# A change to a kernel

A Trainium2 kernel in raw Bass. Each change is traced through the code before it is run; then its result is given, and at the end why.

## The inputs

From the reference program:

~~~python
D_MODEL = 1024
BATCH = 1
SEQ = 256
DEPTH = 2
GRID_W = 64
CTX_LEN = 256
EPS = 1e-6
F_FLOOR = 1e-20
N_MOD = 6
HG_WIDTH = 512
HG_HEADS = 4
HG_DIM = HG_WIDTH // HG_HEADS
CHUNK = 16
SC_WIDTH = 512
SC_HALF = SC_WIDTH // 2
CONV_W = 3
IN_COLS = 5 * HG_WIDTH + 3 * SC_WIDTH
SPLITS = tuple(HG_WIDTH * i for i in range(1, 6)) + (5 * HG_WIDTH + SC_WIDTH, 5 * HG_WIDTH + 2 * SC_WIDTH)
PEER_HEADS = 8
PEER_QDIM = 256
PEER_HALF = PEER_QDIM // 2
N_KEYS = 128
N_EXPERTS = N_KEYS * N_KEYS
PEER_TOPK = 16
PEER_BLOCK = 128
DEPTH_2 = 4
N_MIXERS = 3
N_META = 16
NORM_EPS = 1e-6
FOX_HEADS = 16
FOX_HEAD_DIM = D_MODEL // FOX_HEADS
FOX_Q_BLOCK = 128
FOX_IN = 4 * D_MODEL + FOX_HEADS
GLA_HEADS = 4
GLA_DK = D_MODEL // 2 // GLA_HEADS
GLA_DV = D_MODEL // GLA_HEADS
GLA_GATE_RANK = 16
GLA_GATE_NORMALIZER = 16.0
GLA_CHUNK = 64
GLA_QK = GLA_HEADS * GLA_DK
GLA_V = GLA_HEADS * GLA_DV
GLA_IN = 2 * GLA_QK + 2 * GLA_V + GLA_GATE_RANK
GDN_HEADS = 8
GDN_DK = 128
GDN_DV = 128
def setup_inputs(seed=0):
    out = dict(first_inputs(seed))
    for name, value in second_inputs(seed + 1).items():
        if name != "x":
            out[name + "_2"] = value
    return out
def setup_inputs(seed=0):
    import zlib
    import numpy as np
    out = dict(_drawn_inputs(seed))
    spreads = {}
    factors = {'ctx': 2.673,
     'c_ctx': 3.692,
     'fox_q_gain_2': 8.0,
     'fox_k_gain_2': 8.0,
     'gla_o_gain_2': 4.93,
     'gdn_o_gain_2': 7.38}
    for name, (base, spread) in spreads.items():
        noise = np.random.default_rng([zlib.crc32(name.encode()), seed]).standard_normal(out[name].shape)
        drawn = base * np.exp(spread * noise) if base else spread * noise
        out[name] = __import__('jax').numpy.asarray(drawn.astype(out[name].dtype))
    for name, factor in factors.items():
        out[name] = (out[name] * factor).astype(out[name].dtype)
    return out
~~~

## The kernel

This version passes the check below. Parts that the changes do not touch are left out, as marked.

~~~python
import numpy as np
from collections import namedtuple
from contextlib import ExitStack, contextmanager
import concourse.bass as bass
from concourse import mybir
from concourse.alu_op_type import AluOpType as ALU
F32 = mybir.dt.float32
F32R = mybir.dt.float32r
I32 = mybir.dt.int32
U32 = mybir.dt.uint32
ACT = mybir.ActivationFunctionType
AX = mybir.AxisListType.X
# ... lines 13 to 16 left out
SEQ = 256
# ... lines 18 to 33 left out
KF = D_FF // P
# ... lines 35 to 59 left out
def constants():
# ... lines 61 to 70 left out
    put("pick2", sum((i[:, None] == np.arange(FOX_HEADS)[None, :] + r) for r in (0, 32, 64, 96)))
# ... lines 72 to 82 left out
    both[:, LEVELS - 1] += both[:, LEVELS]
    put("fwd", fwd.reshape(P, -1))
    put("iota", np.arange(TOPK)[None, :])
    return c, both.reshape(P, -1)
class Program:
    def __init__(self, nc):
        self.nc, self.stages, self.used, self.done, self.signals = nc, 0, 0, 0, []
@contextmanager
def stage(k, name, signals):
    k.stages += 1
# ... lines 93 to 99 stand in the diff
    if old:
        k.nc.clear_and_free_semaphores(old)
    else:
        k.nc.all_engine_barrier()
def sbuf(k, es, name, shape, dtype=F32):
# ... lines 105 to 118 left out
def plan_weights(a):
    units = []
    def chunks(w, order):
        for c in order:
            units.append((w[c], w.shape[-1]))
    for l in range(DEPTH):
        chunks(a.w_in[l], (*range(4, 12), *range(4), *range(12, 32)))
        if l == 0:
            for m in range(MOD_FIRST, DEPTH * 48):
                units.append((a.w_mod[m // 48][m % 48], D))
        chunks(a.w_out[l], range(8))
        chunks(a.peer_wq[l], range(16))
    for i in range(4):
# ... lines 132 to 140 left out
        for c in range(KD):
            for k0 in range(0, KF, KD):
                n = min(KD, KF - k0) * P
                units.append((a.w_down_2[i][c][:, k0 * P:k0 * P + n], n))
    return units
def load_unit(k, sp, u):
    if u < len(k.units):
        src, n = k.units[u]
        sp.dma_start(k.ring[:, u % RING, 0:n], src).then_inc(k.landed[u % RING], 16)
class Norm:
    signals = "squares added sum logged root scaled shifted"
    def __init__(self, k, x, T, gain, shift, out, scaled=False):
        self.k, self.x, self.T, self.gain, self.shift, self.out, self.scaled = k, x, T, gain, shift, out, scaled
# ... lines 154 to 159 left out
    def done(self, s):
        return s.scaled if self.shift is None else s.shifted
    def act_square(self, act, s, c):
        act.activation(self.sq[:, c, :], self.x[:, c, :], ACT.Square).then_inc(s.squares, 1)
# ... lines 164 to 166 left out
    def act_root(self, act, s):
        act.wait_ge(s.sum, 1)
        act.activation(self.rstd[:, :], self.bank, ACT.Ln, scale=1.0 / D, bias=self.k.eps[:, 0:1]).then_inc(s.logged, 1)
        act.wait_ge(s.logged, 1)
        act.activation(self.rstd[:, :], self.rstd[:, :], ACT.Exp, scale=-0.5).then_inc(s.root, 1)
    def act_shift(self, act, s, c):
        if self.shift is not None:
            if not self.scaled:
                act.wait_ge(s.scaled, c + 1)
# ... lines 176 to 178 left out
            last.then_inc(s.shifted, 1)
    def pe_sum(self, pe, s):
        pe.wait_ge(s.added, KD - 1)
        pe.matmul(self.bank, self.k.ones, self.total[:, :], start=True, stop=True).then_inc(s.sum, 1)
    def dve_add(self, dve, s):
        for c in range(1, KD):
            dve.wait_ge(s.squares, c + 1)
            if c > 1:
                dve.wait_ge(s.added, c - 1)
            dve.tensor_tensor(self.total[:, :], self.sq[:, 0, :] if c == 1 else self.total[:, :], self.sq[:, c, :],
                              ALU.add).then_inc(s.added, 1)
    def dve_scale(self, dve, s, c):
        if c == 0:
            dve.wait_ge(s.root, 1)
        if self.shift is not None:
# ... lines 194 to 198 left out
        last.then_inc(s.scaled, 1)
def rms_norm(k, name, x, T, gain, out, sp_side):
    norm = Norm(k, x, T, gain, None, out)
    with ExitStack() as es, stage(k, name, norm.signals + " loaded") as (block, s):
# ... lines 203 to 220 left out
class Steps:
# ... lines 222 to 224 left out
    def run(self, evicted):
        for _ in range(2):
            if self.need is not None and self.need <= evicted:
                self.need = next(self.program, None)
    def finish(self):
        while self.need is not None:
# ... lines 231 to 237 left out
def stream(k, name, outs, x, evict, signals="", gain=None, norm=None, split_x=None, ahead=True, tables=False,
           pe_side=nothing, act_side=nothing, dve_side=nothing, tail=3, pool_side=None, sp_side=None, sp_end=None):
    first, n_units = k.used, sum(o[0] for o in outs)
    k.used += n_units
    k.done += n_units
    made_from, k.made = k.made, min(len(k.units), k.used + (SPLIT - 1 if ahead else 0))
# ... lines 244 to 246 left out
    KT, T = x.shape[1], x.shape[2]
# ... lines 248 to 253 left out
    for u in range(n_units):
        here = []
        while gone < len(outs) and last_unit[gone] <= u and len(here) < 2 and (gain is None or u >= LAG):
            here.append(gone)
            gone += 1
        evictions.append(here)
        evicted.append(gone)
    evictions[-1] += range(gone, len(outs))
    before = lambda u: evicted[u - 1] if u > 0 else 0
    def width(u):
        return k.units[u][1]
    with ExitStack() as es, stage(k, name, "x_high x_low took squares added sum logged root scaled shifted " + signals) as (block, s):
        if split_x is None:
            high, low = (sbuf(k, es, n, [P, KT, T], F32R) for n in ("x_high", "x_low"))
        else:
            high, low = split_x
        if gain is not None:
            sq = k.H[:, :, 0:T]
            total = sbuf(k, es, "total", [P, T])
            total_bank = k.bank[SIDE_BANKS[1]][:, 0:T]
        rooted = norm is not None and not norm.scaled
        together = 3 if norm is not None else 1
# ... lines 276 to 278 left out
        def _(sp):
            if sp_side is not None:
# ... lines 281 to 284 left out
            if sp_end is not None:
                sp_end(sp, s)
        if pool_side is not None:
            @block.gpsimd
            def _(pool):
                pool_side(pool, s)
        @block.tensor
        def _(pe):
# ... lines 293 to 297 left out
            elif norm is not None:
                fill(k, pe, 10, 0)
            elif split_x is None:
                fill(k, pe, 4, 0)
            for u, (c, j) in enumerate(unit_of):
# ... lines 303 to 309 left out
                if u == 0 and together > 1:
                    for v in range(1, together):
                        pe.wait_ge(k.low_made, count(first + v))
                    for t in range(KD):
                        pe.wait_ge(s.x_low, t + 1)
                        ends = []
                        for v in range(together):
                            slot = (first + v) % SPLIT
                            for n_pass, (w, xx) in enumerate(((k.w_high, high), (k.w_high, low), (k.w_low, high))):
# ... lines 319 to 324 left out
                for i in range(min(KD, KT - j * KD)):
                    t = j * KD + i
                    if u == 0 and split_x is None:
                        pe.wait_ge(s.x_low, t + 1)
                    cols = slice(i * m, (i + 1) * m)
                    for n_pass, (w, xx) in enumerate(((k.w_high, high), (k.w_high, low), (k.w_low, high))):
# ... lines 331 to 333 left out
                if gain is not None and u == 2:
                    pe.wait_ge(s.added, KD - 1)
                    pe.matmul(total_bank, k.ones, total[:, :], start=True, stop=True).then_inc(s.sum, 1)
                if u == LAG:
                    if gain is not None or rooted:
                        pe.wait_ge(s.logged, 1)
# ... lines 340 to 342 left out
            if steps is not None:
# ... lines 344 to 474 left out
        rows = sbuf(k, es, "rows", [P, 2, 4 * P])
# ... lines 476 to 575 left out
class Modulation:
# ... lines 577 to 586 left out
        self.rows = sbuf(self.k, es, "rows", [P, 3 * P])
# ... lines 588 to 600 left out
    def turned(self, half):
# ... lines 602 to 644 left out
        for l, which in ((0, 1), (1, 0), (1, 1)):
# ... lines 646 to 650 left out
class HgrnSide:
    signals = "turned side_took sig gated fed logs order summed"
    def __init__(self, k, l, values, z, sums, low, gate):
        self.k, self.l, self.values, self.z, self.sums, self.low, self.gate = k, l, values, z, sums, low, gate
# ... lines 655 to 664 left out
    def act(self, act, s):
        k, l, z, sums, low = self.k, self.l, self.z, self.sums, self.low
        def gates(n):
            upper, lower = k.upper[:, l, n:n + 1], k.lower[:, l, n:n + 1]
# ... lines 669 to 678 left out
        def turned(c):
# ... lines 680 to 706 left out
    def dve(self, dve, s):
        k, sums, low = self.k, self.sums, self.low
        order = Order(dve, s.order)
# ... lines 710 to 741 left out
def hgrn_attention(k, q, key, bc, att, mod=None):
# ... lines 743 to 752 left out
    with ExitStack() as es, stage(k, "attend", "logged keyed minused neighbours apart decayed scaled scored copied took") as (block, s):
# ... lines 754 to 778 left out
        def _(act):
# ... lines 780 to 804 left out
            act.activation(grow(1), grow(1), ACT.Exp).then_inc(s.decayed, 1)
# ... lines 806 to 810 left out
            last.then_inc(s.decayed, 1)
# ... lines 812 to 821 left out
            last.then_inc(s.decayed, 1)
# ... lines 823 to 825 left out
        def _(dve):
            def factors(n):
                m = levels[n]
                if n >= 3:
                    dve.wait_ge(s.scored, n - 1)
                dve.wait_ge(s.decayed, n)
                dve.tensor_tensor(qh[:, n % 2, :, :], q, grow(m), ALU.mult).then_inc(s.scaled, 1)
            def take(m):
                dve.wait_ge(s.scored, at[m] + 1)
# ... lines 835 to 840 left out
            def differences(m):
# ... lines 842 to 845 left out
                last.then_inc(s.apart, 1)
# ... lines 847 to 853 left out
            dve.tensor_tensor(kh(0), key[:, 0, :, :], key[:, 1, :, :], ALU.add).then_inc(s.scaled, 1)
            dve.wait_ge(s.logged, 1)
# ... lines 856 to 862 left out
            for n in range(2, NS):
                factors(n)
                if levels[n - 1] == 2:
                    dve.wait_ge(s.copied, 1)
# ... lines 867 to 872 left out
        def _(pe):
            for n, m in enumerate(levels):
                pe.wait_ge(s.scaled, n + 1)
                if m in copied_before:
                    pe.wait_ge(s.copied, copied_before[m])
# ... lines 878 to 890 left out
                        else:
                            last = pe.matmul(bank[:, h * P:(h + 1) * P], keys, queries[:, t * P:(t + 1) * P], start=True, stop=True)
                last.then_inc(s.scored, 1)
                if mod:
                    mod.pe_group(pe, share[n])
def hgrn_outputs(k, s0, q, gate, key, bc, att, from_state, out, conv, mod=None):
    share = mod.share(4 if from_state else 2) if mod else ()
    early, late = (share[:2], share[2:]) if from_state else (share[:0], share)
    with ExitStack() as es, stage(k, "outputs", "grown fed mixed squares sums logged root order conv") as (block, s):
        if from_state:
            conv.place(es)
        grow = sbuf(k, es, "grow", [P, 2, HG_HEADS, SEQ])
        sq = sbuf(k, es, "sq", [P, HG_HEADS * SEQ])
        rstd = sbuf(k, es, "rstd", [P, HG_HEADS * SEQ])
        if mod:
            @block.sync
            def _(sp):
                mod.sp(sp, share)
        @block.gpsimd
        def _(pool):
            if from_state:
                conv.run(pool, s)
            conv.give(pool, s, from_state)
        @block.vector
        def _(dve):
            order = Order(dve, s.order)
            if from_state:
                for d in range(2):
                    dve.wait_ge(s.grown, d + 1)
                    dve.tensor_tensor(grow[:, d, :, :], grow[:, d, :, :], q, ALU.mult).then_inc(s.fed, 1)
            dve.wait_ge(s.root, 1)
# ... lines 922 to 929 left out
        def _(act):
            if from_state:
                act.activation(grow[:, 0, :, :], bc[:, 0, :, :], ACT.Exp).then_inc(s.grown, 1)
                for h in range(HG_HEADS):
                    last = act.activation(grow[:, 1, h, :], bc[:, 1, h, :], ACT.Exp, bias=k.back_total[:, h:h + 1])
                last.then_inc(s.grown, 1)
            act.wait_ge(s.mixed, 1)
            for h in range(HG_HEADS):
                last = act.activation(sq[:, SEQ * h:SEQ * (h + 1)], k.bank[h][:, 0:SEQ], ACT.Square)
            last.then_inc(s.squares, 1)
            act.wait_ge(s.sums, 1)
            for n in range(2):
                last = act.activation(rstd[:, 512 * n:512 * (n + 1)], k.bank[4 + n][:, :], ACT.Ln, scale=1.0 / P, bias=k.eps[:, 0:1])
            last.then_inc(s.logged, 1)
            act.wait_ge(s.logged, 1)
            act.activation(rstd[:, :], rstd[:, :], ACT.Exp, scale=-0.5).then_inc(s.root, 1)
# ... lines 946 to 948 left out
        def _(pe):
# ... lines 950 to 956 left out
            if from_state:
                fill(k, pe, 4, BANKS - 3)
                for d in range(2):
                    pe.wait_ge(s.fed, d + 1)
                    for h in range(HG_HEADS):
                        last = mix(k.state[:, d, h, :], grow[:, d, h, :], h, False, d == 1)
            last.then_inc(s.mixed, 1)
            for g in late:
                mod.pe_group(pe, g)
            pe.wait_ge(s.squares, 1)
            for n in range(2):
                last = pe.matmul(k.bank[4 + n][:, :], k.ones, sq[:, 512 * n:512 * (n + 1)], start=True, stop=True)
            last.then_inc(s.sums, 1)
            if mod:
                mod.pe_turn(pe, 1 if from_state else 0)
            pe.wait_ge(s.logged, 1)
            fill(k, pe, 15, BANKS - 3)
def hgrn_states(k, s0, key, bc, mod=None, conv=None):
    share = mod.share(4) if mod else ()
    early, late = share[:2], share[2:]
    with ExitStack() as es, stage(k, "states", "grown fed turned took summed conv") as (block, s):
        dec = sbuf(k, es, "dec", [P, 2, HG_HEADS, SEQ])
        turned = sbuf(k, es, "turned", [P, 2, 2, HG_HEADS, P])
        if conv:
            @block.gpsimd
            def _(pool):
                conv.run(pool, s)
        @block.scalar
        def _(act):
            for h in range(HG_HEADS):
                act.activation(dec[:, 0, h, :], bc[:, 0, h, :], ACT.Exp, scale=-1.0, bias=bc[:, 0, h, SEQ - 1:SEQ])
            act.activation(dec[:, 1, :, :], bc[:, 1, :, :], ACT.Exp, scale=-1.0).then_inc(s.grown, 1)
# ... lines 989 to 993 left out
        def _(dve):
            dve.wait_ge(s.grown, 1)
            dve.tensor_tensor(dec[:, :, :, :], dec[:, :, :, :], key[:, :, :, :], ALU.mult).then_inc(s.fed, 1)
            for n in range(4):
                dve.wait_ge(s.turned, n + 1)
                dve.tensor_copy(turned[:, n // 2, n % 2, :, :],
                                k.bank[n][:, :].rearrange("p (h d) -> p h d", h=HG_HEADS)).then_inc(s.took, 1)
            dve.wait_ge(s.summed, 1)
# ... lines 1002 to 1004 left out
        def _(pe):
# ... lines 1006 to 1009 left out
            pe.wait_ge(s.fed, 1)
            for n in range(4):
# ... lines 1012 to 1014 left out
                last.then_inc(s.turned, 1)
# ... lines 1016 to 1018 left out
            for d in range(2):
                for h in range(HG_HEADS):
                    for i in range(2):
                        last = pe.matmul(k.bank[4 + d][:, h * P:(h + 1) * P], turned[:, i, d, h, :],
                                         k.v[:, s0 // P + i, h * P:(h + 1) * P], start=(i == 0), stop=(i == 1))
            last.then_inc(s.summed, 1)
class ShortConv:
# ... lines 1026 to 1031 left out
    def run(self, pool, s):
        u, y, product = self.u, self.y, self.product
        order = Order(pool, s.conv)
# ... lines 1035 to 1050 left out
    def give(self, pool, s, from_state):
        if from_state:
            pool.wait_ge(s.grown, 2)
# ... lines 1054 to 1063 left out
def token_mixer_1(k, l, norm):
    with ExitStack() as es:
        proj = sbuf(k, es, "proj", [P, 28, TWO])
        H = k.H
# ... lines 1068 to 1081 left out
        for n, s0 in enumerate((0, SEQ)):
# ... lines 1083 to 1085 left out
            with ExitStack() as inner:
# ... lines 1087 to 1091 left out
                conv = ShortConv(k, l, n == 1, part(16), part(20), part(24), H[:, 4:8, s0:s0 + SEQ])
# ... lines 1093 to 1112 left out
        self.lowest = sbuf(k, es, "lowest", [P, 4])
# ... lines 1114 to 1191 left out
def peer(k, a, l, tiles, norm):
    H = k.H
    with ExitStack() as es:
# ... lines 1195 to 1197 left out
        with ExitStack() as inner:
# ... lines 1199 to 1218 left out
            stream(k, "peer_wq", [(1, P, 0, T)] * (2 * PEER_HEADS), H[:, :, T0:T0 + T],
                   lambda dve, c, bank, s: dve.tensor_copy(qr[:, c, :], bank[:, 0:T]), norm=norm, ahead=False,
                   signals="keys scored scores step spread chosen", pe_side=pe_side, act_side=act_side, dve_side=dve_side, sp_side=sp_side)
        hT = sbuf(k, es, "hT", [P, len(tiles), D])
        peer_experts(k, a, l, tiles, qr, hT, choice)
def peer_experts(k, a, l, tiles, qr, hT, choice):
# ... lines 1225 to 1230 left out
    with ExitStack() as es, stage(k, "experts", slots + " hturned hrows scored took step chosen spread grown weights dotted "
                                  "gelu weighed diag summed out_rows turned added") as (block, s):
        landed = [s.landed0, s.landed1, s.landed2, s.landed3, s.landed4, s.landed5, s.landed6, s.landed7]
        rows = sbuf(k, es, "rows", [P, SLOTS - 2, 2 * D])
# ... lines 1235 to 1243 left out
        keys, scores, expert, top, lowest = choice.keys, choice.scores, choice.expert, choice.top, choice.lowest
# ... lines 1245 to 1416 left out
def project_residual_2(k, name, x, n_units=1, split_x=None, t0=0, out=None):
    T = T2 - t0
# ... lines 1419 to 1445 left out
def head_norms(k, name, sets, ones, width, mean=True, gated=None):
    chunks = [(x, c) for x, _ in sets for c in range(KD)]
    with ExitStack() as es, stage(k, name, "squares summed logged root normed") as (block, s):
# ... lines 1449 to 1472 left out
        def _(dve):
            for n in range(0, len(chunks), 2):
                dve.wait_ge(s.root, n // 2 + 1)
                x, c = chunks[n]
                dve.scalar_tensor_tensor(out=x[:, c:c + 2, :], in0=x[:, c:c + 2, :], scalar=sets[n // KD][1], in1=rstd[:, n:n + 2, :],
                                         op0=ALU.mult, op1=ALU.mult).then_inc(s.normed, 1)
            if gated is not None:
                out, gate = gated
                dve.wait_ge(s.normed, len(chunks) // 2)
                dve.tensor_tensor(out, sets[0][0], gate, ALU.mult)
def fox(k, a, j, gain):
    H = k.H
    with ExitStack() as es:
# ... lines 1486 to 1490 left out
        with ExitStack() as inner:
# ... lines 1492 to 1496 left out
            normed = [(q[:, c, :], k.qgain[:, 0:1]) for c in range(KD)] + [(kk[:, c, :], gk) for c in range(KD)]
            NN = len(normed)
            side_bank = lambda n: k.bank[SIDE_BANKS[n % 2]][:, 0:T2]
            turn_pe, turn_act = turn_values(k, values, v, 1 + NN, NN)
            def evict(dve, c, bank, s, root):
                if c == 0:
                    return dve.tensor_tensor(f[:, 0, :], bank[0:FOX_HEADS, 0:T2], root[0:FOX_HEADS, :], ALU.mult)
                c -= 1
                return dve.tensor_tensor((q, kk, values, gate)[c // KD][:, c % KD, :], bank[:, 0:T2], root[:, :], ALU.mult)
# ... lines 1506 to 1513 left out
            def act_side(act, s):
# ... lines 1515 to 1520 left out
                for n in range(NN + 3):
                    yield n + 2
                    if n < NN:
# ... lines 1524 to 1526 left out
                        act.activation(sq[:, n % 3, :], normed[n][0], ACT.Square).then_inc(s.head_squares, 1)
                    if 2 <= n < NN + 2:
                        act.wait_ge(s.head_summed, n - 1)
                        if n >= 6:
                            act.wait_ge(s.normed, n - 5)
# ... lines 1532 to 1541 left out
            def dve_side(dve, s):
# ... lines 1543 to 1553 left out
                for n in range(NN):
                    yield n + 7
                    dve.wait_ge(s.head_root, n + 1)
                    part, g = normed[n]
                    dve.scalar_tensor_tensor(out=part, in0=part, scalar=g, in1=rstd[:, n % 4, :], op0=ALU.mult, op1=ALU.mult).then_inc(s.normed, 1)
            stream(k, "fox_in", [(1, FOX_HEADS, 0, T2)] + [(1, P, 0, T2)] * 32, k.Y[:, :, :], evict, gain=gain, tables=True, tail=10,
                   signals="order absd expd lned head_squares head_summed head_root normed side_took turned",
# ... lines 1561 to 1563 left out
    project_residual_2(k, "fox_out", H[:, :, t0:T2], t0=t0)
def fox_attention(k, q, kk, v, gate, f):
    H = k.H
    steps = []
    for g in range(4):
        steps += [("last", g), ("pair", 2 * g), ("pair", 2 * g + 1)]
    NS = len(steps)
    rows_of = [1 if kind == "last" else 2 for kind, _ in steps]
    rows_to = [sum(rows_of[:n]) for n in range(NS + 1)]
    with ExitStack() as es, stage(k, "attention", "cleared ends_high ends_low high low rows scored lowest exped rcp normed turned copied mixed gated") as (block, s):
        q_high, q_low = (sbuf(k, es, n, [P, KD, 2 * P], F32R) for n in ("q_high", "q_low"))
        end_high, end_low = (sbuf(k, es, n, [P, KD, P], F32R) for n in ("end_high", "end_low"))
        k_high, k_low = (sbuf(k, es, n, [P, KD, T2], F32R) for n in ("k_high", "k_low"))
        c_rows = sbuf(k, es, "c_rows", [P, T2], F32R)
        pick = sbuf(k, es, "pick", [P, FOX_HEADS], F32R)
        pick_last = sbuf(k, es, "pick_last", [P, 4 * P], F32R)
        pr = sbuf(k, es, "pr", [P, 3, 2, 384])
        pT = sbuf(k, es, "pT", [P, 2, 2, 384])
# ... lines 1582 to 1598 left out
        def _(pool):
            for ap in (end_high, end_low):
                pool.tensor_copy(ap[:, :, :], k.causal[:, 0:P].unsqueeze(1).broadcast_to([P, KD, P])).then_inc(s.cleared, 1)
            pool.tensor_copy(c_rows[:, :], k.causal[:, 0:1].broadcast_to([P, T2])).then_inc(s.cleared, 1)
            pool.tensor_copy(pick_last[:, :], k.causal[:, 0:1].broadcast_to([P, 4 * P])).then_inc(s.cleared, 1)
        def score(pe, n):
            kind, h = steps[n]
            if n >= 2:
                pe.wait_ge(s.lowest, rows_to[n - 1])
            if kind == "last":
                bank = score_bank(n, 0)
                pe.wait_ge(s.low, 4 * (h + 1))
                if n == 0:
                    pe.wait_ge(s.ends_low, 4)
# ... lines 1613 to 1617 left out
                pe.matmul(bank[:, 0:T2], pick_last[:, h * P:(h + 1) * P], c_rows[:, :], start=False, stop=True).then_inc(s.scored, 1)
# ... lines 1619 to 1626 left out
            last.then_inc(s.scored, 1)
        def turn(pe, n):
            kind, h = steps[n]
            if n >= 1:
                pe.wait_ge(s.copied, rows_to[n])
            for r in range(rows_of[n]):
                pe.wait_ge(s.normed, rows_to[n] + r + 1)
# ... lines 1634 to 1636 left out
                last.then_inc(s.turned, 1)
        def mix(pe, n):
# ... lines 1639 to 1641 left out
            pe.wait_ge(s.copied, rows_to[n + 1])
            if pair >= 2:
                pe.wait_ge(s.gated, pair - 1)
# ... lines 1645 to 1656 left out
            last.then_inc(s.mixed, 1)
        @block.tensor
        def _(pe):
            fill(k, pe, 20, BANKS - 1)
            pe.wait_ge(s.cleared, 4)
# ... lines 1662 to 1762 left out
def gla(k, a, gain):
    H = k.H
    NH = 4
    with ExitStack() as es:
# ... lines 1767 to 1770 left out
        low = sbuf(k, es, "low", [16, T2])
# ... lines 1772 to 1775 left out
        with ExitStack() as inner:
# ... lines 1777 to 1790 left out
            def pool_side(pool, s):
                pool.memset(att[:, :, :, :], 0.0)
            def pe_side(pe, s):
                for h in range(NH):
# ... lines 1795 to 1798 left out
                    pe.matmul(side_bank(h), alpha[:, h * P:(h + 1) * P], low[:, :], start=True, stop=True).then_inc(s.made, 1)
# ... lines 1800 to 1836 left out
            stream(k, "gla_in", [(1, 16, 0, T2)] + [(1, P, 0, T2)] * 24, k.Y[:, :, :], evict, gain=gain, tables=True, tail=10,
                   signals="made biased order ready expd lned side_took turned",
                   pe_side=pe_side, act_side=act_side, dve_side=dve_side, pool_side=pool_side)
        gla_attention(k, q, kk, b, att)
        with ExitStack() as es2, stage(k, "gla_mix", "mixed dve_took squares summed logged root") as (block, s):
# ... lines 1842 to 1844 left out
            def _(pe):
                fill(k, pe, 4, BANKS - 1)
                for c in range(KD):
# ... lines 1848 to 1851 left out
                    last.then_inc(s.mixed, 1)
                pe.wait_ge(s.squares, KD)
                pe.wait_ge(s.dve_took, KD)
# ... lines 1855 to 1857 left out
                last.then_inc(s.summed, 1)
                fill(k, pe, 18, BANKS - 1)
            @block.scalar
            def _(act):
                for c in range(KD):
                    act.wait_ge(s.mixed, c + 1)
                    act.activation(sq[:, c, :], k.bank[c][:, 0:T2], ACT.Square).then_inc(s.squares, 1)
                act.wait_ge(s.summed, 1)
                for h in range(NH):
                    last = act.activation(rstd[:, h, :], k.bank[h][:, 0:T2], ACT.Ln, scale=1.0 / (2 * P), bias=k.eps[:, 0:1])
                last.then_inc(s.logged, 1)
                act.wait_ge(s.logged, 1)
                act.activation(rstd[:, :, :], rstd[:, :, :], ACT.Exp, scale=-0.5).then_inc(s.root, 1)
            @block.vector
            def _(dve):
                gain = k.small("gla_o_gain_2")
                for c in range(KD):
                    dve.wait_ge(s.squares, c + 1)
                    dve.scalar_tensor_tensor(out=o[:, c, :], in0=k.bank[c][:, 0:T2], scalar=gain[:, c % 2:c % 2 + 1],
                                             in1=r[:, c, :], op0=ALU.mult, op1=ALU.mult).then_inc(s.dve_took, 1)
                dve.wait_ge(s.dve_took, KD)
                dve.wait_ge(s.root, 1)
                for c in range(KD):
                    dve.tensor_tensor(H[:, c, 0:T2], o[:, c, :], rstd[:, c // 2, :], ALU.mult)
    project_residual_2(k, "gla_out", H[:, :, 0:T2])
def gla_attention(k, q, kk, b, att):
    NH = 4
    whole, full_tiles = T2, 2 * P
    steps = [("diag", 0)] + [("level", l) for l in range(LEVELS)] + [("cross", 0), ("cross", 1)]
    with ExitStack() as es, stage(k, "gla_attend", "apart decayed scaled scored took order") as (block, s):
        dif = sbuf(k, es, "dif", [P, 2, NH, T2])
        kh = sbuf(k, es, "kh", [P, 2, NH, T2])
        qh = sbuf(k, es, "qh", [P, 2, NH, T2])
        def spans(kind, l):
            if kind == "level":
                m = 1 << l
                n = whole if 2 * m <= META else full_tiles
                view = lambda ap, side: halves(ap[:, :, 0:n], m, side)
# ... lines 1896 to 1908 left out
        def _(pool):
            for j in range(1, len(steps)):
                view, middle, near, far = spans(*steps[j])
                if j >= 3:
                    pool.wait_ge(s.scaled, j - 1)
                out = dif[:, j % 2, :, :]
                pool.tensor_tensor(view(out, 0), middle(b[:, :, :]).broadcast_to(near), view(b[:, :, :], 0), ALU.subtract)
                pool.tensor_tensor(view(out, 1), view(b[:, :, :], 1), middle(b[:, :, :]).broadcast_to(far), ALU.subtract).then_inc(s.apart, 1)
        @block.scalar
        def _(act):
            for j in range(1, len(steps)):
                view, *_ = spans(*steps[j])
                act.wait_ge(s.apart, j)
# ... lines 1922 to 1924 left out
                last.then_inc(s.decayed, 1)
        @block.vector
        def _(dve):
            order = Order(dve, s.order)
            def factors(j):
                if j >= 2:
                    dve.wait_ge(s.scored, j - 1)
                ks, qs = kh[:, j % 2, :, :], qh[:, j % 2, :, :]
                if j == 0:
                    dve.tensor_copy(ks, kk[:, :, :])
                    dve.tensor_copy(qs, q[:, :, :]).then_inc(s.scaled, 1)
                    return
                view, *_ = spans(*steps[j])
                dve.wait_ge(s.decayed, j)
                d = dif[:, j % 2, :, :]
                dve.tensor_tensor(view(ks, 0), view(kk[:, :, :], 0), view(d, 0), ALU.mult)
                dve.tensor_tensor(view(qs, 1), view(q[:, :, :], 1), view(d, 1), ALU.mult).then_inc(s.scaled, 1)
            def take(j):
                kind, l = steps[j]
                dve.wait_ge(s.scored, j + 1)
# ... lines 1945 to 1954 left out
            def take_diag():
                dve.wait_ge(s.scored, 1)
# ... lines 1957 to 1970 left out
        def _(pe):
            for j in range(len(steps)):
                pe.wait_ge(s.scaled, j + 1)
# ... lines 1974 to 1980 left out
                last.then_inc(s.scored, 1)
            fill(k, pe, 5, 3)
def gdn(k, a, gain):
    H = k.H
    NH = GDN_HEADS
    with ExitStack() as es:
        qkv = sbuf(k, es, "qkv", [P, 24, T2])
        gate = sbuf(k, es, "gate", [P, NH, T2])
        rows = sbuf(k, es, "rows", [NH, 7, T2])
        with ExitStack() as es1:
# ... lines 1991 to 2002 left out
            def dve_side(dve, s):
                def normed(n):
# ... lines 2005 to 2025 left out
                for j in range(12):
                    yield 2 * j + 5
                    for back in (1, 2, 3):
                        if back == 1:
                            dve.wait_ge(s.last_tap, j + 1)
                        else:
                            dve.wait_ge(s.tap, 2 * j + back - 1)
# ... lines 2033 to 2035 left out
                        last.then_inc(s.tap if back < 3 else s.convolved, 1)
# ... lines 2037 to 2045 left out
            def act_side(act, s):
# ... lines 2047 to 2054 left out
                def squares(j):
# ... lines 2056 to 2058 left out
                def root(n):
                    if n < total_qk:
                        act.wait_ge(s.head_summed, n + 1)
                        if n >= 8:
                            act.wait_ge(s.normed, (n - 8) // 2 + 1)
# ... lines 2064 to 2073 left out
                for j in range(10):
# ... lines 2075 to 2079 left out
                    if j >= 3:
                        yield 2 * j + 5
                        squares(j - 3)
                yield 23
                squares(NH - 1)
                load_tables(act)
                for n in range(total_qk + 1):
                    yield 24 + n // 2
                    root(n)
# ... lines 2089 to 2100 left out
            stream(k, "gdn_in", [(1, NH, 0, T2)] * 2 + [(1, P, 0, T2)] * 32, k.Y[:, :, :], evict, gain=gain, tables=True, tail=10,
                   signals="order ready expd lned tap last_tap convolved silued head_squares head_summed head_root normed side_took",
                   pe_side=pe_side, act_side=act_side, dve_side=dve_side)
        o = sbuf(k, es, "o", [P, NH, T2])
        with ExitStack() as es2:
            A, U, X, XT = (sbuf(k, es2, n, [P, NH, T2]) for n in ("A", "U", "X", "XT"))
# ... lines 2107 to 2111 left out
            gdn_prepare(k, qkv, rows, A, U, X, XT, qg, last_decay, column, kT, vT, o)
            gdn_inverse(k, U, X, XT, o)
            pairs = lambda ap: ap[:, :, :].rearrange("p h t -> p (h t)")[:, 0:2 * D].rearrange("p (i h d) -> p i h d", i=2, h=NH)
            gdn_steps(k, qkv, A, XT, qg, last_decay, column, kT, vT, gate, o, pairs(X)[:, 0], pairs(X)[:, 1], pairs(U))
        head_norms(k, "o_norm", [(o[:, :, :], k.small("gdn_o_gain_2")[:, 0:1])], k.ones, P, gated=(H[:, :, 0:T2], gate[:, :, :]))
# ... lines 2117 to 2119 left out
def gdn_prepare(k, qkv, rows, A, U, X, XT, qg, last_decay, column, kT, vT, grow):
    NH = GDN_HEADS
    q, kk, v = (qkv[:, c * NH:(c + 1) * NH, :] for c in range(3))
    jobs = [(what, i, g) for i in range(3) for what, g in (("fade", 0), ("both", 0), ("fade", 1), ("both", 1), ("grow", 0), ("grow", 1),
                                                           ("kq", 0), ("kq", 1), ("kk", 0), ("kk", 1), ("kT", 0), ("kT", 1), ("vT", 0), ("vT", 1))]
    halves_of = (slice(0, 64), slice(64, P))
    on_act = [what in ("fade", "both", "grow") for what, _, _ in jobs]
    count = lambda j, what: sum(w == what for w, _, _ in jobs[:j + 1])
    four = lambda ap, g: ap[:, 4 * g:4 * g + 4, :]
    with ExitStack() as es, stage(k, "gdn_prepare", "high low cleared columns coled rowed eyes filled act_took dve_took") as (block, s):
        sums = sbuf(k, es, "sums", [P, 2, T2], F32R)
        pick, minus = (sbuf(k, es, n, [P, NH], F32R) for n in ("pick", "minus"))
        eye = sbuf(k, es, "eye", [P, P], F32R)
        later = sbuf(k, es, "later", [P, P], F32R)
        fade, both = X, XT
        took = (s.dve_took, s.act_took)
        @block.gpsimd
        def _(pool):
            pool.tensor_copy(sums[:, :, :], k.causal[:, 0:1].unsqueeze(1).broadcast_to([P, 2, T2])).then_inc(s.cleared, 1)
            for i, (t0, n) in enumerate(TILES2):
                cols = slice(t0, t0 + n)
                pool.wait_ge(s.act_took, 6 * i + 6)
                pool.tensor_tensor(qg[:, :, cols], q[:, :, cols], grow[:, :, cols], ALU.mult)
        @block.vector
        def _(dve):
            for n, row in enumerate((32, 96)):
                dve.wait_ge(s.high, n + 1)
                dve.tensor_tensor(sums[row:row + NH, :, :], rows[:, 2:4, :], sums[row - 32:row - 32 + NH, :, :].bitcast(F32), ALU.subtract).then_inc(s.low, 1)
            dve.wait_ge(s.columns, 1)
            dve.tensor_copy(column[:, 0:2, :, :], k.bank[7][:, 0:6 * NH].rearrange("p (i r h) -> p i r h", i=2, r=3))
            dve.tensor_copy(column[0:META, 2, :, :], k.bank[7][0:META, 6 * NH:9 * NH].rearrange("p (r h) -> p r h", r=3)).then_inc(s.coled, 1)
            dve.wait_ge(s.coled, 1)
            for j, (what, i, g) in enumerate(jobs):
# ... lines 2153 to 2155 left out
                dve.wait_ge(s.filled, j + 1)
                bank = k.bank[j % BANKS]
                if what in ("kq", "kk"):
                    out, by = ((A, fade), (U, both))[what == "kk"]
                    if g == 0:
                        dve.wait_ge(s.act_took, 6 * i + 4)
                    part = lambda ap: four(ap, g)[0:n, :, t0:t0 + n]
                    dve.tensor_tensor(part(out), heads4(bank, n, n), part(by), ALU.mult).then_inc(s.dve_took, 1)
                else:
                    out, row = ((kT, 1), (vT, 0))[what == "vT"]
                    col = column[0:n, i, row, 4 * g:4 * g + 4].unsqueeze(2).broadcast_to([n, 4, P])
                    dve.tensor_tensor(out[0:n, i, 4 * g:4 * g + 4, :], heads4(bank, n, P), col, ALU.mult).then_inc(s.dve_took, 1)
            t0, n = TILES2[1]
            dve.wait_ge(s.act_took, 12)
            dve.tensor_copy(last_decay[:, :], grow[:, :, t0 + n - 1])
        @block.scalar
        def _(act):
            load_tables(act)
            act.wait_ge(s.cleared, 1)
            for row in (0, 64):
                act.copy(sums[row:row + NH, :, :], rows[:, 2:4, :]).then_inc(s.high, 1)
# ... lines 2177 to 2179 left out
            act.copy(later[:, :], k.const("decay_incl")).then_inc(s.eyes, 1)
            act.activation(rows[:, 4, :], rows[:, 1, :], ACT.Exp)
            act.activation(rows[:, 6, :], rows[:, 3, :], ACT.Exp)
            act.activation(rows[:, 5, :], rows[:, 5, :], ACT.Exp).then_inc(s.rowed, 1)
            for j, (what, i, g) in enumerate(jobs):
# ... lines 2185 to 2187 left out
                act.wait_ge(s.filled, j + 1)
# ... lines 2189 to 2191 left out
                last.then_inc(s.act_took, 1)
        @block.tensor
        def _(pe):
            def room(j):
                old = j - BANKS
                if old >= 0:
                    pe.wait_ge(took[on_act[old]], sum(x == on_act[old] for x in on_act[:old + 1]))
                if j == 7:
                    pe.wait_ge(s.coled, 1)
# ... lines 2201 to 2203 left out
            pe.wait_ge(s.eyes, 1)
            pe.wait_ge(s.low, 2)
            for j, (what, i, g) in enumerate(jobs):
# ... lines 2207 to 2218 left out
                for h in range(4):
                    hh = 4 * g + h
                    at = slice(h * P, h * P + n)
                    if what == "fade":
                        for r, half in enumerate(halves_of):
                            pe.matmul(banks[r][0:n, at], picked(pick, half, hh, n), sums[half, r, cols], start=False, stop=False)
                        ends = [pe.matmul(banks[r][0:n, at], sums[half, 0, cols], picked(minus, half, hh, n), start=False, stop=(h == 3))
                                for r, half in enumerate(halves_of)]
                    elif what == "grow":
                        ends = [pe.matmul(banks[r][:, at], picked(pick, half, 4 * r + h, P), sums[half, 0, cols], start=True, stop=True)
# ... lines 2229 to 2233 left out
                if what in ("fade", "grow"):
                    for end in ends:
                        end.then_inc(s.filled, 1)
                else:
                    last.then_inc(s.filled, 1)
                if j == 4:
                    pe.wait_ge(s.rowed, 1)
# ... lines 2241 to 2243 left out
                    last.then_inc(s.columns, 1)
def gdn_inverse(k, U, X, XT, Z):
# ... lines 2246 to 2251 left out
    final = lambda l, i: l == levels(i) - 1
    FIRST = sum(l == 0 for l, _, _ in steps)
    rows_of = (slice(0, HALF), slice(HALF, P))
    upper, lower_rows = rows_of
    n_of = lambda i: P if i < 2 else META
    m_of = lambda i: HALF if i < 2 else META
    tiles = lambda i: rows_of if i < 2 else (slice(0, META),)
    cols_of = lambda i: slice(HALF * i, HALF * i + m_of(i))
    with ExitStack() as es, stage(k, "gdn_inverse", "masks units cut_dve cut_act masked lower copied joined took turned back") as (block, s):
        UM = sbuf(k, es, "UM", [P, NH, P + META])
        mask = sbuf(k, es, "mask", [P, TOP, HALF])
        unit = sbuf(k, es, "unit", [P, HALF])
        meta = sbuf(k, es, "meta", [META, NH, 2, META])
        Uc = Z[:, :, P + META:2 * P + META]
        pair = X[:, :, 0:2 * P].rearrange("p h (w t) -> p h w t", w=2)
        fours = lambda g: slice(4 * g, 4 * g + 4)
        def u_part(i, g):
# ... lines 2269 to 2295 left out
        def _(pool):
            pool.wait_ge(s.masks, 1)
            for j, (l, i, g) in enumerate(steps):
# ... lines 2299 to 2301 left out
                if l == 0 and i == 0:
                    pool.wait_ge(s.cut_dve, 1)
                if l == 0 and i == 1:
                    pool.wait_ge(s.cut_act, 1)
                if l == 1:
                    pool.wait_ge(s.took, at[0, i, g] + 1)
                elif l > 1:
                    pool.wait_ge(s.lower, at[l - 1, i, g] + 1 - FIRST)
                allowed = mask[0:n_of(i), l, 0:n].unsqueeze(1).broadcast_to([n_of(i), 4, n])
                pool.tensor_tensor(part(UM, i, g), u_part(i, g), allowed, ALU.mult).then_inc(s.masked, 1)
        @block.tensor
        def _(pe):
            def turn(j):
# ... lines 2315 to 2317 left out
                if j >= 3:
                    pe.wait_ge(s.back, j - 2)
# ... lines 2320 to 2323 left out
                last.then_inc(s.turned, 1)
            def lower(j):
                l, i, g = steps[j]
                n = m_of(i)
                if l < TOP:
                    pe.wait_ge(s.masked, j + 1)
                if l == 1:
                    pe.wait_ge(s.back, at[0, i, g] + 1)
                else:
                    pe.wait_ge(s.took, at[l - 1, i, g] + 1)
                if j >= FIRST + 2:
                    pe.wait_ge(s.copied, j - 1 - FIRST)
# ... lines 2336 to 2344 left out
                last.then_inc(s.lower, 1)
            def join(j):
                l, i, g = steps[j]
                n = m_of(i)
                pe.wait_ge(s.copied, j + 1 - FIRST)
# ... lines 2350 to 2486 left out
def swiglu(k, gain, t0=0, out=None):
    T = T2 - t0
    with ExitStack() as es:
        high, low = (sbuf(k, es, n, [P, KF, T], F32R) for n in ("hidden_high", "hidden_low"))
# ... lines 2491 to 2535 left out
        before = gain("norm_mix_2", i)
# ... lines 2537 to 2555 left out
        k.lower = sbuf(k, es, "lower", [P, DEPTH, 8])
# ... lines 2557 to 2571 left out
        k.units = plan_weights(a)
# ... lines 2573 to 2606 left out
def lay_out(i):
    A = {}
# ... lines 2609 to 2638 left out
def kernel(**inputs):
# ... lines 2640 to 2642 left out
    A = lay_out(inputs)
# ... lines 2644 to 2649 left out
~~~

## The check

Each version is built for the chip and then run in the instruction-level simulator with its race detector on. The run must end, and the outputs must be finite and agree with the reference within bounds. A version can fail by a data race, a semaphore race, a deadlock, NaN or inf, wrong values, a read of memory that it has not written, or a refusal by the build. The simulator fills memory that was never written with NaN and refuses most reads of bytes that still belong to an earlier tile.

## Change 1, to the kernel above

~~~diff
--- before.py
+++ after.py
@@ -93,7 +93,7 @@
     sems = [k.nc.alloc_semaphore(f"{name}_{s}_{k.stages}") for s in signals.split()]
     settle(k, 2)
     k.signals.append(sems)
-    with k.nc.Block() as block:
+    with k.nc.Block(no_gpsimd_drain=True) as block:
         yield block, namedtuple("Signals", signals)(*sems)
 def settle(k, kept):
     old = k.signals.pop(0) if len(k.signals) >= kept else []
~~~

### Trace

1. The diff has one hunk. In `stage`, `k.nc.Block()` becomes `k.nc.Block(no_gpsimd_drain=True)`. It applies to every block opened through `stage`. By its name it leaves out the drain of the Pool queue at the block's end. No buffer, PSUM bank, semaphore count, shape or index changes. `alloc_semaphore`, `settle(k, 2)` and `k.signals.append(sems)` stay in place.

2. What used the omitted drain? It covers Pool writes that no semaphore inside the block reports. Three are visible. In `gla`, `pool.memset(att[:, :, :, :], 0.0)` has no `then_inc`. In `gdn_prepare`, `pool.tensor_tensor(qg[:, :, cols], ...)` has none on any of its three trips. In `hgrn_outputs`, `conv.give(pool, s, from_state)` runs last, but its body is left out.

3. First case: `att` is filled during `gla_in` and next used in `gla_attention`, where DVE takes scores from PSUM. The stages differ, so only the boundary orders them. The memset is Pool's only work in `gla_in`, issued at the start, while 25 units stream. Elapsed time orders nothing, so the question passes to the boundary.

4. Second case: for `i = 2`, Pool waits `s.act_took >= 18`, then multiplies into the last columns of `qg`. PE still has the kq, kk, kT and vT jobs of tile 2 ahead. `gdn_inverse` comes next and `gdn_steps` reads `qg` a stage later. Pool also reads `grow`, which is `o`, and `gdn_inverse` receives that buffer as `Z` with `Uc = Z[:, :, P + META:2 * P + META]`. That is a write-after-read across one boundary, again needing Pool's completion.

5. What stands at a boundary after the change? The next `stage` calls `settle(k, 2)` before opening its block. With fewer than two sets kept, `old` is empty and `k.nc.all_engine_barrier()` runs. Stage 1 sees length 0 and stage 2 sees length 1, so both take the barrier. Stage 3 sees length 2, pops stage 1's set and takes `k.nc.clear_and_free_semaphores(old)`.

6. Does the clear path order engines as the barrier path does? The `else` makes the two calls alternatives for the same boundary, which points to a barrier inside the clearing call. Its body is not printed. The freed set is two stages old at stage n: stage n-2 was closed by the boundary before stage n-1, so its waits are past before the clear. The flag does not alter these semaphore lifetimes.

7. Would a barrier cover Pool data writes or only its sequencer? The Trainium skill's PSUM page says an increment on a nop is no completion signal, while one on a drain waits for the engine to go idle. A purely sequencer barrier would leave step 4's qg product unordered. The all-engine barrier is described as a drain and wait across all five engines, so Pool's own part includes a drain. On that account the block's extra Pool drain is redundant for compute instructions.

8. Is there a Pool DMA that a barrier drain might not cover? The printed Pool bodies hold only `memset`, `tensor_copy`, `tensor_tensor` and waits. The weight loads use `sp.dma_start` with `k.landed`. The bodies of `conv.run`, `conv.give` and `peer_experts` are left out, so any gather there cannot be examined; the signals `landed0` to `landed7` in `experts` show that its slots have completion semaphores.

9. Inside a block, the eight Q7 cores are not ordered by program order. `ShortConv.run` uses `Order(pool, s.conv)` and the `gdn_inverse` loop waits on `s.took` and `s.lower`. The flag acts only at the end, so these waits are untouched. `gdn_prepare`'s `cleared` copy also reaches its readers through semaphores.

10. Can the omission hang anything? No wait names a value that a block-end drain supplies; `s.cleared`, `s.masked` and `s.apart` are all incremented by the compute instructions. The printed Pool code makes no output DMA. No numeric value, instruction operand or allocation changes.

11. Weighing: the riskiest accesses are the unsignalled `qg` product with its read of `o`, and the `att` memset, each crossing a boundary. Both close on `settle`, through `k.nc.all_engine_barrier()` or the clearing call in its place, provided Pool's drain belongs to that barrier. If that drain were missing, a data race would come first. The forecast is a pass, with real doubt on that point.

Verdict before the run: it passes the check (chance of passing: 64 in 100).

### Result

The version failed with a data race.

~~~text
RaceCondition: Single-core race (core 0)
WRITE(pair_55) without proper synchronization with prior op READ(y_43) which is Pool instruction #14, but this WRITE is only synchronized with Pool instructions through #13.
Prior Instruction I-2510 :  PL TensorTensor out=[dt.float32@H_7_set+2048:[[4096, 128], [512, 4], [1, 256]]] in=[dt.float32@y_43_set:[[1024, 128], [1, 1024]], dt.float32@proj_28_set+10240:[[14336, 128], [512, 4], [1, 256]]] op=AluOpType.mult 
Current Instruction I-2795 : DVE TensorTensor wait:S[attend_scored_54]>=1 out=[dt.float32@pair_55_set+1028:[[8192, 128], [8, 128], [1, 4]]] in=[dt.float32@H_7_set+260:[[4096, 128], [512, 4], [8, 32], [1, 4]], dt.float32@H_7_set+259:[[4096, 128], [512, 4], [8, 32], [0, 4]]] op=AluOpType.subtract 
~~~

## Trying a fix

The message sets Pool #14, I-2510, which reads `y_43` and `proj_28` and writes `H_7` from 2048, against DVE I-2795, which writes `pair_55` in `attend` and is ordered only behind Pool #13. The output is `H[:, 4:8, 0:SEQ]`, the slice given to `ShortConv` at `s0 = 0`; #14 is likely the product at the tail of `conv.give`. `pair_55` likely reuses the freed bytes of `y_43`. The added `no_gpsimd_drain=True` removed the drain that ordered DVE behind that tail, and the boundary does not replace it. The `att` memset and the last `qg` product have the same slip. A repair must drain Pool where its tail is unreported. An argument of `stage` does this, also for left-out Pool bodies, while blocks with Pool idle or awaited stay undrained.

~~~diff
--- before.py
+++ after.py
@@ -89,10 +89,10 @@
         self.nc, self.stages, self.used, self.done, self.signals = nc, 0, 0, 0, []
 @contextmanager
-def stage(k, name, signals):
+def stage(k, name, signals, pool_settled=False):
     k.stages += 1
     sems = [k.nc.alloc_semaphore(f"{name}_{s}_{k.stages}") for s in signals.split()]
     settle(k, 2)
     k.signals.append(sems)
-    with k.nc.Block(no_gpsimd_drain=True) as block:
+    with k.nc.Block(no_gpsimd_drain=pool_settled) as block:
         yield block, namedtuple("Signals", signals)(*sems)
 def settle(k, kept):
@@ -263,5 +263,5 @@
     def width(u):
         return k.units[u][1]
-    with ExitStack() as es, stage(k, name, "x_high x_low took squares added sum logged root scaled shifted " + signals) as (block, s):
+    with ExitStack() as es, stage(k, name, "x_high x_low took squares added sum logged root scaled shifted " + signals, pool_side is None) as (block, s):
         if split_x is None:
             high, low = (sbuf(k, es, n, [P, KT, T], F32R) for n in ("x_high", "x_low"))
@@ -1571,5 +1571,5 @@
     rows_of = [1 if kind == "last" else 2 for kind, _ in steps]
     rows_to = [sum(rows_of[:n]) for n in range(NS + 1)]
-    with ExitStack() as es, stage(k, "attention", "cleared ends_high ends_low high low rows scored lowest exped rcp normed turned copied mixed gated") as (block, s):
+    with ExitStack() as es, stage(k, "attention", "cleared ends_high ends_low high low rows scored lowest exped rcp normed turned copied mixed gated", True) as (block, s):
         q_high, q_low = (sbuf(k, es, n, [P, KD, 2 * P], F32R) for n in ("q_high", "q_low"))
         end_high, end_low = (sbuf(k, es, n, [P, KD, P], F32R) for n in ("end_high", "end_low"))
@@ -1839,5 +1839,5 @@
                    pe_side=pe_side, act_side=act_side, dve_side=dve_side, pool_side=pool_side)
         gla_attention(k, q, kk, b, att)
-        with ExitStack() as es2, stage(k, "gla_mix", "mixed dve_took squares summed logged root") as (block, s):
+        with ExitStack() as es2, stage(k, "gla_mix", "mixed dve_took squares summed logged root", True) as (block, s):
             sq = sbuf(k, es2, "sq", [P, KD, T2])
             rstd = sbuf(k, es2, "rstd", [P, NH, T2])
@@ -1885,5 +1885,5 @@
     whole, full_tiles = T2, 2 * P
     steps = [("diag", 0)] + [("level", l) for l in range(LEVELS)] + [("cross", 0), ("cross", 1)]
-    with ExitStack() as es, stage(k, "gla_attend", "apart decayed scaled scored took order") as (block, s):
+    with ExitStack() as es, stage(k, "gla_attend", "apart decayed scaled scored took order", True) as (block, s):
         dif = sbuf(k, es, "dif", [P, 2, NH, T2])
         kh = sbuf(k, es, "kh", [P, 2, NH, T2])
@@ -2258,5 +2258,5 @@
     tiles = lambda i: rows_of if i < 2 else (slice(0, META),)
     cols_of = lambda i: slice(HALF * i, HALF * i + m_of(i))
-    with ExitStack() as es, stage(k, "gdn_inverse", "masks units cut_dve cut_act masked lower copied joined took turned back") as (block, s):
+    with ExitStack() as es, stage(k, "gdn_inverse", "masks units cut_dve cut_act masked lower copied joined took turned back", True) as (block, s):
         UM = sbuf(k, es, "UM", [P, NH, P + META])
         mask = sbuf(k, es, "mask", [P, TOP, HALF])
~~~

The `outputs`, `gla_in` and `gdn_prepare` blocks drain Pool again, so #14 is complete before `attend` writes. Undrained blocks have either no Pool body or a counted one: PE waits for four `cleared`, ACT for every `apart`, and PE for `masked`. No count or buffer size changes. The remaining risk is `gdn_inverse`, where left-out lines could leave the last `masked` unawaited, or a boundary that needs Pool's drain for another reason. A pass is likely. Chance of passing: 88 in 100.

The patched version passed the check.

The run confirms that the drains restored by default cure the fault. It tests neither the `att` nor the `qg` place alone, and the patched version was not run on a chip. The try says that the `att` memset and the last `qg` product have the same slip; that is not shown, since Pool's later `apart` and `masked` increments follow them in its queue and may order some of the later accesses. Nor must a repair be a drain: an increment on the tail that the later stage waits for would also do. Every stage that is not marked drains Pool again, so the patch gives up the change also in `rms_norm` and `head_norms`, whose printed lines show no Pool work, and in `attend`; that blocks with Pool idle or awaited stay undrained holds only for the marked ones. That every undrained block is idle or counted rests partly on left-out lines, a guess in `gdn_inverse`.

## Why change 1 failed

The rule that decides the case: an engine's work at the end of a block is ordered before later work on other engines only by a completion that they wait for, or by a wait for that completion on any engine or a drain of that engine, followed by a barrier or by a signal that they wait for. In the passing kernel `k.nc.Block()` supplied that drain for Pool's unreported tail. From the third stage on, `settle` takes its clearing branch, which does not order DVE behind that tail here; this comes from the message, which does not test the barrier branch.

On a chip, the Trainium skill's PSUM page says a sequencer increment does not prove completion, so the order is missing there too if the boundary is sequencer-only. Its body is not printed, and much work separates the two accesses: harm is unclear, not run.

The trace in hindsight. Step 6 went wrong: "points to a barrier inside the clearing call". Step 7 took a description of an all-engine barrier as a statement about `k.nc.all_engine_barrier()` in this code, after naming the sequencer-only risk itself. From stage 3 on, the path is in any case `k.nc.clear_and_free_semaphores(old)`, and step 6's barrier inside that call was an inference from the `else`. Step 11 rested the pass on both.

The printed lines offered a warning: a flag named `no_gpsimd_drain` removes the one Pool drain in sight, and unsignalled work such as `pool.tensor_tensor(qg[:, :, cols], ...)` has no completion of its own that another engine could wait for.

Step 2 was also too narrow in saying that the drain covers Pool writes: the access that raced is a Pool read. It listed `conv.give(pool, s, from_state)`, yet no later step asked what happens when the buffers that it reads, such as `y`, are released and a later stage writes those bytes. The `att` and `qg` risks of steps 3 and 4 were candidates closed on an unproven barrier. Step 3's "only the boundary orders them" is itself unproven: in `gla_attend` Pool's `apart` increments follow the memset in its queue, and DVE's `factors(1)` waits behind the first of them through `s.decayed`; whether DVE first uses `att` before that wait rests on left-out lines. No run shows them racing; the patched version drains both stages.

To carry over. When a change removes an engine's drain at a block's end, list that engine's last unsignalled reads and writes in each block, including reads of buffers about to be released. Close each only on a completion wait, or on a drain followed by a barrier or a waited signal, known to remain, not on a barrier whose body is unseen.
